# A change to a kernel

A Trainium2 kernel in raw Bass. Each change is traced through the code before it is run; then its result is given, and at the end why.

## The inputs

From the reference program:

~~~python
D_MODEL = 1024
BATCH = 1
SEQ = 1024
DEPTH = 1
N_META = 16
EPS = 1e-6
N_BRANCH = 4
POOL_WINDOWS = (2, 4, 8, 16)
POOL_GROUP = 64
POOL_W = POOL_GROUP * 4
MLA_HEADS = 8
QK_NOPE = 64
QK_ROPE = 32
V_DIM = 64
Q_RANK = 256
KV_RANK = 128
ROPE_THETA = 10000.0
MLA_W = MLA_HEADS * V_DIM
Q_BLOCK = 128
CONF_W = 256
CONF_K = 31
SC_W = 256
SC_K = 3
IN_SPLITS = (POOL_W, POOL_W,
             Q_RANK, KV_RANK, QK_ROPE, MLA_W,
             2 * CONF_W, CONF_W,
             3 * SC_W, SC_W,
             N_BRANCH * D_MODEL)
IN_W = sum(IN_SPLITS)
N_MEM = 256
D_MIX = D_MODEL
ML_HEADS = 4
ML_DH = D_MIX // 2 // ML_HEADS
ML_W = ML_HEADS * ML_DH
ML_CHUNK = 64
CONV_W = 4
FX_HEADS = 8
FX_DH = (D_MIX - ML_W) // FX_HEADS
FX_W = FX_HEADS * FX_DH
X_HEADS = 4
X_DH = D_MODEL // X_HEADS
D_FF = 4 * D_MODEL
IN_SIZES = (2 * ML_W, ML_W, ML_W, ML_HEADS, ML_HEADS, FX_W, FX_W, FX_W, FX_HEADS)
IN_COLS = 4 * ML_W + 2 * ML_HEADS + 3 * FX_W + FX_HEADS
def setup_inputs(seed=0):
    out = dict(first_inputs(seed))
    for name, value in second_inputs(seed + 1).items():
        if name != "x":
            out[name + "_2"] = value
    return out
def setup_inputs(seed=0):
    import zlib
    import numpy as np
    out = dict(_drawn_inputs(seed))
    spreads = {}
    factors = {'gate_bias': 8.0,
     'q_norm_g': 8.0,
     'kv_norm_g': 8.0,
     'conf_dw_b': 4.3,
     'conf_ln_g': 2.965,
     'conf_ln_b': 7.571,
     'ml_conv_b_2': 8.0,
     'ml_b_i_2': 64.0,
     'ml_b_f_2': 42.072,
     'fx_b_f_2': 34.928,
     'ln_x_2': 6.886,
     'ln_mem_2': 4.911}
    for name, (base, spread) in spreads.items():
        noise = np.random.default_rng([zlib.crc32(name.encode()), seed]).standard_normal(out[name].shape)
        drawn = base * np.exp(spread * noise) if base else spread * noise
        out[name] = __import__('jax').numpy.asarray(drawn.astype(out[name].dtype))
    for name, factor in factors.items():
        out[name] = (out[name] * factor).astype(out[name].dtype)
    return out
~~~

## The kernel

This version passes the check below. Parts that the changes do not touch are left out, as marked.

~~~python
from contextlib import ExitStack, contextmanager
import numpy as np
import concourse.bass as bass
from concourse import mybir
F32 = mybir.dt.float32
F32R = mybir.dt.float32r
ALU = mybir.AluOpType
ACT = mybir.ActivationFunctionType
AX = mybir.AxisListType
ds = bass.ds
P = 128
D = 1024
KT = D // P
S = 1024
ST = S // P
META = 16
L = META + S
A_PITCH = S + 64
HB = 512
# ... lines 20 to 94 left out
def ml_width(s):
    tb, sb = ML_STEPS[s]
    first = max(sb * P, tb * HB)
    return first, (tb + 1) * HB - first
# ... lines 99 to 188 left out
        n0 = self.n
# ... lines 190 to 193 left out
def block_kernel(nc, x_d, meta_d, units_d, blocks_d, vecs_d, grows_d, consts_d, rope_d, poolw_d, mem_d, out_d):
# ... lines 195 to 207 left out
    with ctx:
# ... lines 209 to 214 left out
        A_hi = sb("A_hi", [P, KT, A_PITCH], F32R)[:, :, A_PITCH - L:A_PITCH]
        A_lo = sb("A_lo", [P, KT, A_PITCH], F32R)[:, :, A_PITCH - L:A_PITCH]
        w_base = nc.sbuf_base
        w_raw = sb("w_raw", [P, 2, 1024])
        w_hi = sb("w_hi", [P, 2, 1024], F32R)
        w_lo = sb("w_lo", [P, 2, 1024], F32R)
# ... lines 221 to 253 left out
        cq_hi = ar("cq_hi", 32768, [P, 2, S], F32R)
        cq_lo = ar("cq_lo", 40960, [P, 2, S], F32R)
        ckv_hi = ar("ckv_hi", 49152, [P, L], F32R)
        ckv_lo = ar("ckv_lo", 53312, [P, L], F32R)
        rope = ar("rope", 57472, [P, L])
        mx_k = ar("mx_k", 61696, [P, 2, S + 64])[:, :, 64 - META:S + 64]
        mx_p = ar("mx_p", 70400, [P, 2912])
        mx_vs = ar("mx_vs", 82176, [P, 2, 10, P], F32R)
        mx_o = ar("mx_o", 92416, [P, S])
# ... lines 263 to 270 left out
        cq_raw = ar("cq_raw", 61632, [P, 2, S])
        ckv_raw = ar("ckv_raw", 70848, [P, L])
        cq_sq = ar("cq_sq", 0, [P, 2, S])
        ckv_sq = ar("ckv_sq", 8192, [P, L])
        diag = ar("diag", 12352, [P, ST, P])
        diag_meta = ar("diag_meta", 16448, [P, META])
        zc = ar("zc", 33024, [P, 2, 30 + L])
        c_gate = ar("c_gate", 41600, [P, 2, L])
# ... lines 279 to 286 left out
        sc_c = ar("sc_c", 0, [P, 2, L])
        sc_u = ar("sc_u", 8320, [P, 2, L])
# ... lines 289 to 292 left out
        pv = ar("pv", 0, [P, 2, L])
        win_a = ar("win_a", 8320, [P, L])
        win_b = ar("win_b", 12480, [P, L])
# ... lines 296 to 348 left out
        A_raw = nc.alloc_sbuf_tensor_at("A_lo_raw", [P, KT, A_PITCH], F32, offset=a_lo_base)[:, :, A_PITCH - L:A_PITCH]
        A_high = nc.alloc_sbuf_tensor_at("A_hi_raw", [P, KT, A_PITCH], F32, offset=a_base)[:, :, A_PITCH - L:A_PITCH]
# ... lines 351 to 379 left out
        ps = ctx.enter_context(nc.psum_tensor("ps", [P, 8, HB], F32))
        def pair(k):
            return ps[:, 2 * k:2 * k + 2, :]
        def quad(k):
            return ps[:, 4 * k:4 * k + 4, 0:L // 4]
# ... lines 385 to 387 left out
        w_hi_ready, w_lo_ready, unit_done = sem("w_hi_ready"), sem("w_lo_ready"), sem("unit_done")
        settled = sem("settled")
        act_chain, dve_chain = sem("act_chain"), sem("dve_chain")
        consts_in, meta_in, late_in, x_in = sem("consts_in"), sem("meta_in"), sem("late_in"), [sem(f"x_in{c}") for c in range(4)]
# ... lines 392 to 397 left out
        st_sq, st_col, st_std, st_diag, st_bc, cq_f, cq_h, cq_l = (sem(f"cq_{k}") for k in
            ("sq", "col", "std", "diag", "bc", "f", "h", "l"))
        kr_ready = sem("kr_ready")
        mx = {k: sem(f"mx_{k}") for k in ("fd", "zeros", "q", "k", "meta", "v", "sc", "nm", "p", "t", "ph", "pl", "vh", "vl", "ml", "pv", "o",
# ... lines 402 to 419 left out
        ml = {k: sem(f"ml_{k}") for k in ("negm", "fd", "z", "conv", "qh", "ql", "sc", "mask", "decay", "pT", "num", "h1", "sq",
                                          "ss", "std", "h2", "hT", "out")}
        xa = {k: sem(f"xa_{k}") for k in ("k", "fd", "hi", "lo", "sc", "nm", "p", "pn", "t", "th", "tl", "o", "out")}
# ... lines 423 to 439 left out
        def _(sp):
# ... lines 441 to 443 left out
            def fx_loads():
# ... lines 445 to 466 left out
                def next_load(n):
                    sp.wait_ge(w_lo_ready, n - 1)
# ... lines 469 to 501 left out
            def mx_loads():
                n0 = FIRST["mla_heads"]
                def next_load(n):
                    sp.wait_ge(w_lo_ready, n - 1)
# ... lines 506 to 520 left out
            def gb_first_loads(n0, units, pool_in):
# ... lines 522 to 532 left out
                for u in range(units):
                    sp.wait_ge(w_lo_ready, n0 + u - 1)
# ... lines 535 to 589 left out
            for name, iterations, widths in SEGMENTS:
# ... lines 591 to 595 left out
                elif name == "conf_in":
                    for n in range(n0 + 4, n0 + 6):
                        sp.wait_ge(w_lo_ready, n - 1)
# ... lines 599 to 601 left out
                elif name == "w_o":
                    gb_loads()
                    for u in range(8):
                        sp.wait_ge(w_lo_ready, n0 + u - 1)
# ... lines 606 to 608 left out
                elif name == "w_out":
                    for n in range(n0 + 2, n0 + 8):
                        sp.wait_ge(w_lo_ready, n - 1)
# ... lines 612 to 616 left out
                elif iterations == 1:
                    for u, width in enumerate(widths):
                        if n0 + u >= 2:
                            sp.wait_ge(w_lo_ready, n0 + u - 1)
                        load(n0 + u, (n0 + u) % 2, width)
                else:
                    with sp.Fori(0, iterations) as i:
                        for u, width in enumerate(widths):
                            sp.wait_ge(w_lo_ready, i * len(widths) + (n0 + u - 1))
# ... lines 626 to 638 left out
            sp.wait_ge(w_lo_ready, UNITS)
# ... lines 640 to 690 left out
        def _(pool):
            def low(n, slot):
                pool.wait_ge(w_hi_ready, n + 1)
                nc.gpsimd.tensor_tensor(w_lo[:, slot, :], w_raw[:, slot, :], w_hi[:, slot, :].bitcast(F32),
                                        ALU.subtract).then_inc(w_lo_ready, 1)
# ... lines 696 to 704 left out
            def low_held(n, e_hi, e_lo, count):
                for u in range(count):
                    pool.wait_ge(w_hi_ready, n + u + 1)
                    nc.gpsimd.tensor_tensor(e_lo[:, u, :], w_raw[:, (n + u) % 2, :], e_hi[:, u, :].bitcast(F32),
                                            ALU.subtract).then_inc(w_lo_ready, 1)
# ... lines 710 to 751 left out
            first = FIRST["sc_in"]
            lows(n0 + 10, first + 2)
# ... lines 754 to 756 left out
            low(first + 2, first % 2)
            token_sum(2)
            token_sum(3)
            low(first + 3, (first + 1) % 2)
            token_sum(4)
            token_low(0)
            low(first + 4, first % 2)
            token_sum(5)
            token_low(1)
            low(first + 5, (first + 1) % 2)
            token_sum(6)
            token_sum(7)
            low(first + 6, first % 2)
            token_sum(8)
            token_sum(9)
            low(first + 7, (first + 1) % 2)
            token_low(2)
            low(first + 8, first % 2)
            token_low(3)
            lows(first + 9, first + 12)
            lows(first + 12, a)
# ... lines 778 to 789 left out
            def normalised(h, lows_done):
# ... lines 791 to 793 left out
                pool.wait_ge(w_lo_ready, lows_done)
# ... lines 795 to 868 left out
        def _(pe):
            def passes(outs, slot, off, kts, m, hi, lo, step=P, first=True, final=True):
                last = None
                for j, k in enumerate(kts):
                    o = off + j * step
                    for q, (w, v) in enumerate(((w_hi, hi), (w_hi, lo), (w_lo, hi))):
                        for out, cols in outs:
                            last = nc.tensor.matmul(out, w[:, slot, o:o + m], v[:, k, cols] if k is not None else v[:, cols],
                                                    start=(first and j == 0 and q == 0),
                                                    stop=(final and j == len(kts) - 1 and q == 2))
                return last
            def halves(k, rows=slice(0, P), off=META):
                return [(ps[rows, 2 * k, :], slice(off, off + HB)), (ps[rows, 2 * k + 1, :], slice(off + HB, off + S))]
            def unit(n, slot, k):
                pe.wait_ge(w_lo_ready, n + 1)
                passes(halves(k), slot, 0, range(KT), P, A_hi, A_lo).then_inc(unit_done, 1)
            def unit_meta(n, slot, k):
                pe.wait_ge(w_lo_ready, n + 1)
                q = L // 4
                passes([(ps[:, 4 * k + c, 0:q], slice(c * q, (c + 1) * q)) for c in range(4)], slot, 0, range(KT), P,
# ... lines 889 to 908 left out
            def lead_in(c0, n0, units, pairs=(0, 1), half=1):
                cols = slice(META + half * HB, META + (half + 1) * HB)
                def work(o):
# ... lines 912 to 914 left out
                    for u in range(units):
                        if o == 4:
                            pe.wait_ge(w_lo_ready, n0 + u + 1)
                        for k in range(2 * (o - 4), 2 * (o - 4) + 2):
                            for q, (w, v) in enumerate(((w_hi, A_hi), (w_hi, A_lo), (w_lo, A_hi))):
# ... lines 920 to 922 left out
            def lead_out(name, n0, units, pairs=(0, 1), half=0):
                pe.wait_ge(s_norm["lo"], NORM_END[name])
                for u in range(units):
                    passes(halves(pairs[u])[half:half + 1], (n0 + u) % 2, 0, range(KT), P, A_hi, A_lo).then_inc(unit_done, 1)
            def sweep_unit(n, slot, kp, hi, lo, off, tiles=TILES, free=None, signal=True, bank=0, low=None):
                pe.wait_ge(w_lo_ready, n + 1)
                last = None
                for o, t in enumerate(tiles):
# ... lines 931 to 936 left out
                    for j, q in parts:
                        k, (v, w) = 2 * kp + j, ((hi, w_hi), (hi, w_lo), (lo, w_hi))[q]
# ... lines 939 to 945 left out
            def sweep_tiles(n, e_hi, e_lo, hi, lo, off, free, then=None, two=False):
                held = [(e_hi, e_lo, kp) for kp in range(4)]
                if two:
                    held[2:] = [(w_hi, w_lo, n % 2), (w_hi, w_lo, (n + 1) % 2)]
                for o, t in enumerate(TILES):
                    free(o)
                    tok = slice(off + t * P, off + (t + 1) * P)
                    for kp, (wh, wl, slot) in enumerate(held):
                        if o == 0:
                            pe.wait_ge(w_lo_ready, n + kp + 1)
# ... lines 956 to 961 left out
                            last.then_inc(unit_done, 1)
                    if o + 1 < ST:
                        last.then_inc(bank_done, 1)
                    if then is not None:
                        then(o)
            pe.wait_ge(consts_in, 32)
            pe.wait_ge(s_norm["xn"], 1)
            for j in range(KT):
                last = nc.tensor.transpose(ps[:, 4, j * META:(j + 1) * META], pre_t[1][0:META, 0, j * P:(j + 1) * P],
                                           ident[0:META, 0:META])
            last.then_inc(s_norm["tr"], 1)
            n0 = FIRST["mla_in"]
            lead = lead_in(1, n0, 2, (2, 3), half=0)
            for t in range(ST):
                pe.wait_ge(s_norm["xn"], t + 2)
                if t >= 2:
                    pe.wait_ge(s_norm["lo"], t)
                transposes(lambda j: pre_t[1][:, (t + 1) % 2, j * P:(j + 1) * P],
                           lambda j: ps[:, 2 * (t % 2) + j // 4, (j % 4) * P:(j % 4 + 1) * P], KT).then_inc(s_norm["tr"], 1)
                lead(t)
            lead_out("pre", n0, 2, (2, 3), half=1)
            unit_meta(n0 + 2, n0 % 2, 0)
            pe.wait_ge(st_sq, 1)
            for b in range(ST):
                for t in range(2):
                    last = nc.tensor.matmul(ps[:, 5, 32 + b:33 + b], cq_sq[:, t, b * P:(b + 1) * P], ones[:, 0:1],
                                            start=(t == 0), stop=(t == 1))
            last.then_inc(st_col, 1)
            pe.wait_ge(w_lo_ready, n0 + 4)
            outs = halves(3)
            slot = (n0 + 3) % 2
            passes(outs, slot, 0, range(0, 4), P, A_hi, A_lo, final=False)
            pe.wait_ge(in_evac, 3)
            pe.wait_ge(st_diag, 1)
# ... lines 996 to 1008 stand in the diff
                pe.wait_ge(w_lo_ready, n + 1)
                last = passes([(ps[:, bank, :], slice(hb * HB, hb * HB + HB))], n % 2, 256 * e, range(2), P, cq_hi, cq_lo)
                last.then_inc(*((unit_done, 1) if e and hb else (mx["fd"], 1)))
            pe.wait_ge(st_diag, 2)
            for hb in range(2):
                nc.tensor.matmul(ps[:, hb, :], ones, diag[:, 4 * hb:4 * hb + 4, :], start=True, stop=True)
            nc.tensor.matmul(ps[:, 5, 64:64 + META], ones[0:META, :], diag_meta[0:META, :], start=True, stop=True).then_inc(st_bc, 1)
            def mx_key(h, bank):
                n, e = n0 + 2 * (h // 2), h % 2
                pe.wait_ge(w_lo_ready, n + 1)
                for hb in (1, 0):
                    o, cols = 512 + 128 * e + 64 * (1 - hb), slice(META + hb * HB, META + hb * HB + HB)
                    for x, (w, v) in enumerate(((w_hi, ckv_hi), (w_hi, ckv_lo), (w_lo, ckv_hi))):
                        last = nc.tensor.matmul(ps[:, bank, :], w[:, n % 2, o:o + P], v[:, cols], start=(hb == 1 and x == 0),
                                                stop=(hb == 0 and x == 2))
                last.then_inc(mx["fd"], 1)
            def mx_value(i, hb, bank):
                n = n0 + 2 * i
                pe.wait_ge(w_lo_ready, n + 1)
                for b in range(4):
                    cols = slice(META + (4 * hb + b) * P, META + (4 * hb + b + 1) * P)
                    for x, (v, w) in enumerate(((ckv_hi, w_hi), (ckv_hi, w_lo), (ckv_lo, w_hi))):
                        last = nc.tensor.matmul(ps[:, bank, b * P:(b + 1) * P], v[:, cols], w[:, n % 2, 832:960],
                                                start=(x == 0), stop=(x == 2))
                last.then_inc(mx["fd"], 1)
            def mx_gate(i, hb, part):
                n = n0 + 2 * i + 1
                if part == 0:
                    pe.wait_ge(w_lo_ready, n + 1)
                cols = slice(META + hb * HB, META + hb * HB + HB)
                for x in range(12 * part, 12 * part + 12):
                    k = x // 3
                    w, v = ((w_hi, A_hi), (w_hi, A_lo), (w_lo, A_hi))[x % 3]
                    last = nc.tensor.matmul(ps[:, 7, :], w[:, n % 2, k * P:(k + 1) * P], v[:, k, cols], start=(x == 0), stop=(x == 23))
                if part:
                    last.then_inc(*((unit_done, 1) if hb else (mx["fd"], 1)))
            def mx_fill(h, s):
                i, none = h // 2, lambda: None
                def key():
                    mx_key(h + 1, 1)
                def query(hb, bank, ready=None):
                    def work():
                        if ready is not None:
                            pe.wait_ge(*ready)
                        mx_query(h + 1, hb, bank)
# ... lines 1054 to 1076 left out
            def mx_scores(h, s):
# ... lines 1078 to 1086 left out
                for ab in range(2):
# ... lines 1088 to 1099 left out
                    for at_, c, w in parts:
                        x, y = max(at_, d), min(at_ + w, d + P)
                        last = nc.tensor.matmul(flat[:, at_:at_ + w], mx_q[:, e, qs], mx_k[:, e, c:c + w], start=True, stop=x >= y)
                        if x < y:
                            last = nc.tensor.matmul(flat[:, x:y], mx_ident[:, :], mx_future[:, x - d:y - d], start=False, stop=True)
                    if ab == 0 and j == 3:
                        last = nc.tensor.matmul(ps[:, 1, 400:400 + META], mx_q[:, e, (qb + 1) * P:(qb + 2) * P], mx_k[:, e, 0:META],
# ... lines 1107 to 1118 left out
                        pe.wait_ge(mx["pl"], g - 1)
                    at_ = [base + 2 * c * P, base + n + 48 + 2 * c * P]
                    at_ += [at_[0] + P, at_[1] + P] if c < j else [at_[1] + P, base + n]
                    for x, o in enumerate(at_):
                        last = nc.tensor.transpose(ps[:, 4 + g % 2, x * P:(x + 1) * P], mx_p[:, o:o + P], ident)
                    last.then_inc(mx["t"], 1)
            def mx_row_turn(h):
                g, e = MX_CHUNKS * h + 10, h % 2
                pe.wait_ge(mx["pl"], g - 1)
                pe.wait_ge(mx["inv"], h + 1)
                nc.tensor.transpose(ps[0:ST, 4 + g % 2, 0:P], stat[:, 16 + 8 * e:24 + 8 * e], ident).then_inc(mx["t"], 1)
            def mx_values(h, s):
                k, e, j = 4 * h + s, h % 2, MX_J[s]
                pe.wait_ge(mx["pl"], MX_CHUNKS * h + MX_FIRST[s] + j + 1)
                if s == 0:
                    pe.wait_ge(mx["vl"], h + 1)
                    pe.wait_ge(mx["ml"], 2 * h + 2)
                if k == 0:
                    pe.wait_ge(mx["meta"], 2)
                if k >= 1:
                    pe.wait_ge(mx["o"], k)
                r0 = (k % 2) * 256
                whole = [(kb, t) for kb in range(2 * j + 1) for t in (mx_th, mx_tl)]
                for x, (kb, t) in enumerate(whole[:1] + [(kb, t) for kb in ("own", "meta_a", "meta_b") for t in (mx_th, mx_tl)] + whole[1:]):
                    end = MX_T_AT[j] + j
                    if kb == "own":
                        v, w, out = mx_vs[:, e, 2 * j + 1, :], t[:, end, 256:384], ps[:, 6, r0 + P:r0 + 256]
                    elif kb == "meta_a":
                        v, w, out = mx_vs[:, e, 8, :], t[:, end, 384:512], ps[:, 6, r0:r0 + P]
                    elif kb == "meta_b":
                        v, w, out = mx_vs[:, e, 9, :], t[:, end, 384:512], ps[:, 6, r0 + P:r0 + 256]
                    else:
                        cols = slice((kb % 2) * 256, (kb % 2) * 256 + 256)
                        v, w, out = mx_vs[:, e, kb, :], t[:, MX_T_AT[j] + kb // 2, cols], ps[:, 6, r0:r0 + 256]
# ... lines 1153 to 1163 stand in the diff
                for x, (v, w) in enumerate(((ckv_hi, w_hi), (ckv_hi, w_lo), (ckv_lo, w_hi))):
                    nc.tensor.matmul(ps[0:64, 1, h * META:(h + 1) * META], w[:, slot, h * 64:(h + 1) * 64], v[:, 0:META],
                                     start=(x == 0), stop=(x == 2))
            for x, (v, w) in enumerate(((ckv_hi, w_hi), (ckv_hi, w_lo), (ckv_lo, w_hi))):
                last = nc.tensor.matmul(ps[0:META, 6, :], v[:, 0:META], w[:, slot, HB:2 * HB], start=(x == 0), stop=(x == 2))
            last.then_inc(unit_done, 1)
            mx_value(0, 0, 4)
            mx_value(0, 1, 5)
            mx_scores(0, 0)
            mx_query(1, 0, 7)
            for h in range(HEADS):
                for s in range(4):
                    j = MX_J[s]
                    behind_scores, at_end = mx_fill(h, s)
                    mx_turn(h, s, range(0, min(2, j + 1)))
                    if s < 3:
                        mx_scores(h, s + 1)
                    elif h + 1 < HEADS:
                        mx_scores(h + 1, 0)
                    if j >= 2:
                        mx_turn(h, s, (2,))
                    behind_scores()
                    if s or h:
                        mx_values(*((h, s - 1) if s else (h - 1, 3)))
                    if j >= 3:
                        mx_turn(h, s, (3,))
                    if s == 3:
                        mx_row_turn(h)
                    at_end()
            mx_values(7, 3)
            pe.wait_ge(mx["sil"], 8)
            pe.wait_ge(mx["pl"], MX_CHUNKS * HEADS)
            n0 = FIRST["conf_in"]
            for u in range(6):
# ... lines 1198 to 1206 left out
            def gates(b, kts, hi, lo, after_first=None, before_product=None, banks=None):
                n0 = FIRST[f"gates_{b}"]
                def four_tiles(i):
                    for h in range(2):
# ... lines 1211 to 1217 left out
                        pe.wait_ge(w_lo_ready, i * 6 + (n0 + u + 1))
# ... lines 1219 to 1222 left out
                        for e in range(2):
                            pe.wait_ge(g_mul, i * 4 + (GATED[b] + 2 * h + e + 1))
                            last = passes(halves(2 + e, off=0), (n0 + u) % 2, e * kts * P, range(kts), P, hi, lo)
# ... lines 1226 to 1325 left out
            def pool_products():
                pe.wait_ge(late_in, 32)
# ... lines 1328 to 1368 left out
            def first_qk(ks):
                cols = slice(META + HB, META + 2 * HB)
                for k in ks:
                    for q, (w, v) in enumerate(((w_hi, A_hi), (w_hi, A_lo), (w_lo, A_hi))):
                        nc.tensor.matmul(ps[:, 3, :], w[:, (n0 + 1) % 2, k * P:(k + 1) * P], v[:, k, cols],
                                         start=(k == 0 and q == 0), stop=(k == KT - 1 and q == 2))
            for o in range(5, ST):
                ln1_tile(o)
                ln1_lead(o)
                if o == 5:
                    pe.wait_ge(y_cp, 2 * ST)
                    pe.wait_ge(w_lo_ready, n0 + 2)
# ... lines 1381 to 1407 left out
            def ml_fill(p):
                m, part = p // 2, p % 2
                n, hb = n0 + m // 2, m % 2
                if part == 0:
                    if hb == 0:
                        pe.wait_ge(w_lo_ready, n + 1)
# ... lines 1414 to 1418 left out
                for x in range(12 * part, 12 * part + 12):
                    k = x // 3
                    w, v = ((w_hi, A_hi), (w_hi, A_lo), (w_lo, A_hi))[x % 3]
                    last = nc.tensor.matmul(ps[:, 4 + m % 2, :], w[:, n % 2, k * P:(k + 1) * P], v[:, k, cols],
                                            start=(x == 0), stop=(x == 23))
                if part:
                    last.then_inc(*((unit_done, 1) if hb else (ml["fd"], 1)))
# ... lines 1426 to 1483 left out
            def fx_half(m, bank, lo, hi):
                u, hb = m // 2, m % 2
                if lo == 0:
                    pe.wait_ge(w_lo_ready, n0 + u + 1)
# ... lines 1488 to 1490 left out
                for x in range(lo, hi):
                    k, q = x // 3, x % 3
                    w, v = ((w_hi, A_hi), (w_hi, A_lo), (w_lo, A_hi))[q]
# ... lines 1494 to 1555 left out
            def fx_fill(piece):
                if piece <= FX_FILL:
                    fx_half(3 + piece // 2, 7, 12 * (piece % 2), 12 * (piece % 2) + 12)
                else:
                    q = piece - FX_FILL - 1
                    n = FIRST["x_k"] + q
                    pe.wait_ge(w_lo_ready, n + 1)
# ... lines 1563 to 1567 left out
                    for x in range(24):
                        k = x // 3
                        w, v = ((w_hi, mem_hi_a), (w_hi, mem_lo_a), (w_lo, mem_hi_a))[x % 3]
# ... lines 1571 to 1615 left out
            def xv_part(n, mt, a, bank, lo, hi):
                for x in range(lo, hi):
                    j = x // 3
                    v, w = ((mem_hi_x, w_hi), (mem_hi_x, w_lo), (mem_lo_x, w_hi))[x % 3]
# ... lines 1620 to 1623 left out
            for u in range(6):
                if u == 4:
                    pe.wait_ge(xa["lo"], 1)
                pe.wait_ge(w_lo_ready, n0 + u + 1)
# ... lines 1628 to 1632 left out
            def xq_part(m, lo, hi):
                h, f, dt = m // 4, m // 2 % 2, m % 2
                n = n0 + 2 * h + dt
                if lo == 0:
                    pe.wait_ge(w_lo_ready, n + 1)
# ... lines 1638 to 1641 left out
                for x in range(lo, hi):
                    k = x // 3
                    w, v = ((w_hi, A_hi), (w_hi, A_lo), (w_lo, A_hi))[x % 3]
                    last = nc.tensor.matmul(ps[:, 4 + m % 2, :], w[:, n % 2, k * P:(k + 1) * P], v[:, k, xa_tokens(f, META)],
                                            start=(x == 0), stop=(x == 23))
                if hi == 24:
                    last.then_inc(*((unit_done, 1) if f else (xa["fd"], 1)))
            def xfill(g, part):
# ... lines 1650 to 1653 left out
                elif t < 6:
                    a, mt = (t - 2) // 2, t % 2
                    if part == 0 and mt == 0:
                        pe.wait_ge(w_lo_ready, n0 + 8 + a + 1)
# ... lines 1658 to 1761 left out
        def _(act):
            chain = Chain(act, act_chain)
            fn = nc.scalar.activation
            def feed(n, slot, half):
                act.wait_ge(w_landed[slot], (half + 1) * 16)
                fn(w_hi[:, slot, :], w_raw[:, slot, :], ACT.Copy).then_inc(w_hi_ready, 1)
            def feed_held(n, e_hi, count=2):
                for u in range(count):
                    act.wait_ge(w_landed[(n + u) % 2], ((n + u) // 2 + 1) * 16)
                    fn(e_hi[:, u, :], w_raw[:, (n + u) % 2, :], ACT.Copy).then_inc(w_hi_ready, 1)
# ... lines 1772 to 1785 left out
            def after(n_first, i, per, u):
                n = n_first + u
                if isinstance(i, int):
                    n += i * per
                    if n + 2 < UNITS:
                        act.wait_ge(unit_done, n + 1)
                        feed(n + 2, n % 2, (n + 2) // 2)
                else:
                    act.wait_ge(unit_done, i * per + (n + 1))
                    feed(i * per + (n + 2), n % 2, i * (per // 2) + (n + 2) // 2)
# ... lines 1796 to 1831 left out
            act.dma_start(consts[:, :, :], consts_d).then_inc(consts_in, 16)
            for c in range(4):
                act.dma_start(X[:, 2 * c:2 * c + 2, :], x_t[:, 2 * c:2 * c + 2, :]).then_inc(x_in[c], 16)
            act.dma_start(pool_w[:, :, :], poolw_d).then_inc(late_in, 16)
            act.dma_start(rope[:, :], rope_d).then_inc(late_in, 16)
            feed(0, 0, 0)
            feed(1, 1, 0)
            act.wait_ge(meta_in, 16)
            act.wait_ge(consts_in, 32)
            chain(fn(pre_t[2][0:META, :], meta_x[0:META, :], ACT.Square, accum_out=stat[0:META, 16:17]))
            fn(stat[0:META, 17:18], stat[0:META, 16:17], ACT.Sqrt, scale=1.0 / D, bias=vec("eps", rows=slice(0, META)))\
                .then_inc(s_norm["std"], 1)
            for t in range(ST + 1):
                if t < ST:
                    act.wait_ge(x_in[t // 2], 16)
                    chain(fn(pre_t[2][:, :], X[:, t, :], ACT.Square, accum_out=stat[:, t:t + 1]))
                    fn(stat[:, 8 + t:9 + t], stat[:, t:t + 1], ACT.Sqrt, scale=1.0 / D, bias=vec("eps")).then_inc(s_norm["std"], 1)
                act.wait_ge(s_norm["tr"], t + 1)
                if t == 0:
                    fn(A_hi[:, :, 0:META], ps[:, 4, 0:KT * META].rearrange("p (a b) -> p a b", b=META), ACT.Copy)\
                        .then_inc(s_norm["hi"], 1)
                else:
                    fn(A_hi[:, :, META + (t - 1) * P:META + t * P], pair((t - 1) % 2).rearrange("p a (b c) -> p (a b) c", c=P),
                       ACT.Copy).then_inc(s_norm["hi"], 1)
            n0 = FIRST["mla_in"]
            act.wait_ge(s_norm["lo"], ST + 1)
            for u in range(2):
                done(n0, 0, 4, u)
                fn(cq_raw[:, u, :], pair(2 + u), ACT.Identity).then_inc(in_evac, 1)
                after(n0, 0, 4, u)
            act.wait_ge(in_evac, 2)
            fn(cq_sq[:, :, :], cq_raw[:, :, :], ACT.Square).then_inc(st_sq, 1)
            act.wait_ge(st_col, 1)
            fn(stat[:, 32:40], ps[:, 5, 32:40], ACT.Sqrt, scale=1.0 / 256, bias=vec("eps")).then_inc(st_std, 1)
            fn(quarters(ckv_raw[:, :]), quad(0), ACT.Identity).then_inc(in_evac, 1)
# ... lines 1867 to 1879 stand in the diff
            def mx_key_take(h, bank):
                e = h % 2
                act.wait_ge(mx["fd"], MX_FILLED["key", h])
                for hb in range(2):
                    fn(mx_k[0:64, e, META + hb * HB:META + (hb + 1) * HB], ps[64 * hb:64 * hb + 64, bank, :], ACT.Copy).then_inc(mx["k"], 1)
                act.wait_ge(mx["meta"], 1)
                fn(mx_k[0:64, e, 0:META], mx_km[0:64, h * META:(h + 1) * META], ACT.Copy).then_inc(mx["k"], 1)
            def mx_value_take(i, hb, bank):
                act.wait_ge(mx["fd"], MX_FILLED["value", i, hb])
                if i:
                    act.wait_ge(mx["vl"], 2 * i)
                fn(mx_vraw[:, 4 * hb:4 * hb + 4, :], ps[:, bank, :].rearrange("p (a b) -> p a b", b=P), ACT.Identity).then_inc(mx["v"], 1)
            def mx_value_high(h):
                c, e = 64 * (h % 2), h % 2
                act.wait_ge(mx["v"], 2 * (h // 2) + 2)
                act.wait_ge(mx["meta"], 2)
                act.wait_ge(mx["zeros"], 1)
                if h >= 2:
                    act.wait_ge(mx["pv"], 4 * (h - 1))
                fn(mx_vs[:, e, 0:ST, c:c + 64], mx_vraw[:, :, c:c + 64], ACT.Copy).then_inc(mx["vh"], 1)
                for ab, r0 in enumerate((0, 32)):
                    fn(mx_vs[r0:r0 + META, e, 8 + ab, c:c + 64], mx_vm[0:META, 64 * h:64 * h + 64], ACT.Copy).then_inc(mx["vh"], 1)
            def mx_silu(i, hb):
                if hb:
                    act.wait_ge(unit_done, n0 + 2 * i + 2)
                else:
                    act.wait_ge(mx["fd"], MX_FILLED["gate", i])
                    if i:
                        act.wait_ge(mx["out"], i)
                fn(mx_sil[:, hb * HB:(hb + 1) * HB], ps[:, 7, :], ACT.Silu).then_inc(mx["sil"], 1)
            def mx_high(i):
                act.wait_ge(mx["g"], i + 1)
                if i == 2:
                    act.wait_ge(mx["vl"], HEADS)
                fn(mla_hi[:, i, :], mx_sil[:, :], ACT.Copy).then_inc(mx["hi"], 1)
            def mx_early(h, s):
# ... lines 1916 to 1921 left out
                if s == 1 and odd:
                    mx_silu(i, 0 if i == 3 else 1)
                    if i < 3:
                        after(n0, 0, 8, 2 * i + 1)
                if s == 2 and not odd and i:
                    mx_high(i - 1)
                if s == 3 and not odd:
                    if i < 3:
                        mx_silu(i, 0)
                    after(n0, 0, 8, 2 * i)
                if s == 3 and odd:
                    if i < 3:
                        mx_value_take(i + 1, 0, 7)
                    else:
                        mx_silu(3, 1)
                        after(n0, 0, 8, 7)
# ... lines 1938 to 1978 left out
            after(m0, 0, 1, 0)
# ... lines 1980 to 1982 left out
            for h in range(HEADS):
                for s in range(4):
# ... lines 1985 to 2000 left out
                    if k == 0:
                        act.wait_ge(kr_ready, 2)
                        for band in (slice(64, 96), slice(96, 128)):
                            fn(mx_k[band, 1, :], mx_k[band, 0, :], ACT.Copy).then_inc(mx["k"], 1)
            mx_high(3)
            n0 = FIRST["conf_in"]
            for u in range(6):
# ... lines 2008 to 2014 left out
                after(n0, 0, 6, u)
# ... lines 2016 to 2018 left out
            def gates(b, branch, after_first=None, before_last=None):
                n0 = FIRST[f"gates_{b}"]
                sigs = (sig, sig_mla)
                def four_tiles(i):
                    for h in range(2):
                        for e in range(2):
# ... lines 2025 to 2030 left out
                            after(n0, i, 6, u)
# ... lines 2032 to 2035 left out
                        after(n0, i, 6, 3 * h + 2)
# ... lines 2037 to 2051 left out
            for u in range(8):
# ... lines 2053 to 2057 left out
                after(n0, 0, 8, u)
# ... lines 2059 to 2098 left out
            for t in range(2):
# ... lines 2100 to 2102 left out
                after(n0, 0, 4, t)
# ... lines 2104 to 2135 left out
            def split_hi(src, ready, tiles=range(KT)):
                for k in tiles:
                    ready(k)
                    fn(A_hi[:, k, META:L], src[:, k, :], ACT.Copy).then_inc(sp_hi, 1)
# ... lines 2140 to 2165 left out
            act.dma_start(post_g[:, :], grows_d[1:2, :].to_broadcast([P, D])).then_inc(late_in, 16)
# ... lines 2167 to 2175 left out
            for kp in range(2):
                after(n0, 0, 8, kp)
# ... lines 2178 to 2200 left out
            after(n0, 0, 1, 0)
# ... lines 2202 to 2210 left out
            for u in range(2):
                done(n0, 0, 2, u)
                fn(qz[:, u, 3:3 + S], pair(1 + u), ACT.Identity).then_inc(ml["z"], 1)
                after(n0, 0, 2, u)
# ... lines 2215 to 2232 left out
            after(n0, 0, 4, 0)
            ml_silu(0, 1)
            for kp in range(1, 3):
                after(n0, 0, 4, kp)
# ... lines 2237 to 2244 left out
            after(n0, 0, 4, 3)
            act.wait_ge(r_new, 3)
            n0 = FIRST["ml_heads"]
            def ml_take(m):
# ... lines 2249 to 2252 left out
                else:
                    act.wait_ge(ml["fd"], m // 2 + 1)
# ... lines 2255 to 2260 left out
                if hb:
                    after(n0, 0, 10, m // 2)
# ... lines 2263 to 2309 left out
            def fx_values():
                for kp in range(3):
                    after(n0, 0, 4, kp)
# ... lines 2313 to 2315 left out
                after(n0, 0, 4, 3)
# ... lines 2317 to 2416 left out
            for u in range(2):
                after(n0, 0, 8, u)
# ... lines 2419 to 2430 left out
            for u in range(6):
                after(n0, 0, 6, u)
# ... lines 2433 to 2438 left out
            def xq_high(m):
# ... lines 2440 to 2442 left out
                else:
                    act.wait_ge(xa["fd"], 2 * h + dt + 1)
# ... lines 2445 to 2447 left out
                if f:
                    after(n0, 0, 10, 2 * h + dt)
# ... lines 2450 to 2478 left out
            for g in range(32):
# ... lines 2480 to 2482 left out
                if (h, t) == (3, 6):
                    act.wait_ge(unit_done, n0 + 10)
                    fn(x_vh[:, 0, :, :], ps[:, 4:6, 0:256], ACT.Copy).then_inc(xa["hi"], 1)
                    after(n0, 0, 10, 9)
# ... lines 2487 to 2489 left out
                if (h, t) == (3, 4):
                    after(n0, 0, 10, 8)
# ... lines 2492 to 2500 left out
            for u in range(2):
                after(n0, 0, 8, u)
# ... lines 2503 to 2629 left out
        def _(dve):
# ... lines 2631 to 2665 left out
                    dve.wait_ge(s_norm["std"], 1)
                    chain(v.reciprocal(stat[0:META, 17:18], stat[0:META, 17:18]))
                    v.scalar_tensor_tensor(xn[0:META, 0, :], meta_x[0:META, :], stat[0:META, 17:18], g[0:META, :],
                                           ALU.mult, ALU.mult).then_inc(s_norm["xn"], 1)
                nt = t + 1
                if nt < ST:
                    dve.wait_ge(s_norm["std"], nt + 2)
                    chain(v.reciprocal(stat[:, 8 + nt:9 + nt], stat[:, 8 + nt:9 + nt]))
                    if nt >= 1:
                        dve.wait_ge(s_norm["tr"], nt)
                    v.scalar_tensor_tensor(xn[:, (nt + 1) % 2, :], X[:, nt, :], stat[:, 8 + nt:9 + nt], g[:, :],
                                           ALU.mult, ALU.mult).then_inc(s_norm["xn"], 1)
                dve.wait_ge(s_norm["hi"], t + 2)
                if t < 0:
                    v.tensor_tensor(A_lo[:, :, 0:META], ps[:, 4, 0:KT * META].rearrange("p (a b) -> p a b", b=META),
                                    A_hi[:, :, 0:META].bitcast(F32), ALU.subtract).then_inc(s_norm["lo"], 1)
                else:
                    cols = slice(META + t * P, META + (t + 1) * P)
                    v.tensor_tensor(A_lo[:, :, cols], pair(t % 2).rearrange("p a (b c) -> p (a b) c", c=P),
                                    A_hi[:, :, cols].bitcast(F32), ALU.subtract).then_inc(s_norm["lo"], 1)
            n0 = FIRST["mla_in"]
            r64, r96 = slice(64, 96), slice(96, 128)
            def rotary(dst_of, src_of, tmp, rope_cols):
                chain(v.tensor_tensor(tmp[r64, 0:rope_cols.stop - rope_cols.start], src_of(r96), rope[r96, rope_cols], ALU.mult))
                chain(v.tensor_tensor(dst_of, src_of(r64), rope[r64, rope_cols], ALU.mult))
                return v.tensor_tensor(dst_of, dst_of, tmp[r64, 0:rope_cols.stop - rope_cols.start], ALU.add)
            id_b = ident.rearrange("p (a c) -> p a c", a=1).to_broadcast([P, ST, P])
            def diagonal(dst, c):
                return v.tensor_tensor(dst, id_b, stat[:, c:c + 8].rearrange("p (a b) -> p a b", b=1).to_broadcast([P, ST, P]),
                                       ALU.mult)
            dve.wait_ge(st_std, 1)
            chain(v.reciprocal(stat[:, 32:40], stat[:, 32:40]))
            diagonal(diag[:, :, :], 32).then_inc(st_diag, 1)
            dve.wait_ge(st_bc, 1)
# ... lines 2700 to 2723 stand in the diff
                i, e = h // 2, h % 2
                cols = slice(hb * HB, hb * HB + HB)
                if e and hb:
                    dve.wait_ge(unit_done, n0 + 2 * i + 1)
                else:
                    dve.wait_ge(mx["fd"], MX_FILLED["query", h, hb])
                v.scalar_tensor_tensor(mx_q[:, e, cols], ps[:, bank, :], 96 ** -0.5, rope[:, META + cols.start:META + cols.stop],
                                       ALU.mult, ALU.mult).then_inc(mx["q"], 1)
            def mx_meta_low(h):
                c, e = 64 * (h % 2), h % 2
                for x, r0 in enumerate((0, 32)):
                    dve.wait_ge(mx["vh"], 3 * h + x + 2)
                    v.tensor_tensor(mx_vs[r0:r0 + META, e, 8 + x, 64 - c:128 - c], mx_vm[0:META, 64 * h:64 * h + 64],
                                    mx_vs[0:META, e, 8, c:c + 64].bitcast(F32), ALU.subtract).then_inc(mx["ml"], 1)
            def mx_scores_of(j, ab):
                n = (2 * j + ab + 1) * P + (0 if (j, ab) == (3, 1) else META)
                return ps[:, 2 * ab:2 * ab + 2, :].rearrange("p a b -> p (a b)")[:, 0:n] if n > HB else ps[:, 2 * ab, 0:n]
            def mx_maximum(h, s, ab):
                k, e, j = 4 * h + s, h % 2, MX_J[s]
                c = 64 + 8 * e + 2 * j + ab
                dve.wait_ge(mx["sc"], 2 * k + ab + 1)
                if (j, ab) == (3, 0):
                    chain(v.tensor_reduce(stat[:, 32 + e:33 + e], ps[:, 1, 400:400 + META], AX.X, ALU.max, negate=True))
                if (j, ab) == (3, 1):
                    chain(v.tensor_reduce(stat[:, 34 + e:35 + e], mx_scores_of(j, ab), AX.X, ALU.max, negate=True))
                    v.tensor_tensor(stat[:, c:c + 1], stat[:, 32 + e:33 + e], stat[:, 34 + e:35 + e], ALU.min).then_inc(mx["nm"], 1)
                else:
                    v.tensor_reduce(stat[:, c:c + 1], mx_scores_of(j, ab), AX.X, ALU.max, negate=True).then_inc(mx["nm"], 1)
            def mx_turned_low(h, s, cs):
                j = MX_J[s]
                for c in cs:
                    g, o = MX_CHUNKS * h + MX_FIRST[s] + c, MX_T_AT[j] + c
                    dve.wait_ge(mx["ph"], 10 * h + MX_FIRST[s] + c + 1)
                    v.tensor_tensor(mx_tl[:, o, :], ps[:, 4 + g % 2, :], mx_th[:, o, :].bitcast(F32), ALU.subtract).then_inc(mx["pl"], 1)
            def mx_take(h, s):
# ... lines 2759 to 2763 left out
                v.tensor_tensor(mx_o[own, j * 256:j * 256 + 256], ps[own, 6, r0:r0 + 256], mx_low[own, k % 2, :], ALU.add)\
# ... lines 2765 to 2772 left out
            def mx_gated(i):
                dve.wait_ge(mx["si"], i + 1)
                dve.wait_ge(mx["o"], 8 * i + 8)
                v.tensor_tensor(mx_sil[:, :], mx_sil[:, :], mx_o[:, :], ALU.mult).then_inc(mx["g"], 1)
# ... lines 2777 to 2783 left out
            dve.wait_ge(cq_l, 2)
# ... lines 2785 to 2830 left out
            for t in range(2):
                dve.wait_ge(unit_done, n0 + 3 + t)
                v.tensor_tensor(quarters(zc[:, t, 30:30 + L]), quad(t), quarters(c_gate[:, t, :]), ALU.mult).then_inc(cz, 1)
# ... lines 2834 to 2844 left out
            def gates(b, first, kind, before_last=None):
                n0 = FIRST[f"gates_{b}"]
                if first:
# ... lines 2848 to 2941 left out
            def wadd(dst, src, lag, first, rows=slice(0, P)):
                chain(v.tensor_tensor(dst[rows, first:L], src[rows, first:L], src[rows, first - lag:L - lag], ALU.add))
            def pool_mean(t):
                return v.scalar_tensor_tensor(pool_p[:, t, :], win_a[:, META:L], vec("pool_inv", t), pv[:, t, META:L],
# ... lines 2946 to 2948 left out
            chain(v.tensor_copy(win_a[q64, META:L], win_b[q64, META:L]))
# ... lines 2950 to 3005 left out
                    v.tensor_tensor(G22[:, part, :], G22[:, part, :], G12[:, part, :], ALU.add).then_inc(ff["add"], 1)
# ... lines 3007 to 3015 left out
            def split_lo_tile(key, src, k):
                dve.wait_ge(sp_hi, SPLIT[key] + k + 1)
                v.tensor_tensor(A_lo[:, k, META:L], src[:, k, :], A_hi[:, k, META:L].bitcast(F32), ALU.subtract)\
# ... lines 3019 to 3032 left out
            chain(v.tensor_copy(win_a[0:64, META:L], win_b[0:64, META:L]))
# ... lines 3034 to 3095 left out
            dve.wait_ge(late_in, 48)
# ... lines 3097 to 3519 left out
                    v.tensor_tensor(Q22[:, part, :], Q22[:, part, :], Q12[:, part, :], ALU.add).then_inc(ff["add"], 1)
# ... lines 3521 to 3546 left out
            for n in range(FF_N):
# ... lines 3548 to 3561 left out
                first, second = m % 2 == 0, m % 2 == 1
# ... lines 3563 to 3572 left out
                if first and j == 4:
# ... lines 3574 to 3583 left out
                if first and j == 6:
# ... lines 3585 to 3596 left out
                if first and j == 6:
# ... lines 3598 to 3628 left out
        for hb in range(2):
# ... lines 3630 to 3755 left out
def _rope():
    f = np.float32
    inv = (f(1.0) / (f(10000.0) ** (np.arange(0, 32, 2, dtype=f) / f(32)))).astype(f)
    ang = np.arange(L, dtype=f)[None, :] * inv[:, None]
    cos, sin = np.cos(ang).astype(f), np.sin(ang).astype(f)
    t = np.ones((P, L), f)
# ... lines 3762 to 3764 left out
def kernel(**inputs):
# ... lines 3766 to 3772 left out
    arrays = {
# ... lines 3774 to 3781 left out
        "rope": _rope(),
# ... lines 3783 to 3791 left out
~~~

## The check

Each version is built for the chip and then run in the instruction-level simulator with its race detector on. The run must end, and the outputs must be finite and agree with the reference within bounds. A version can fail by a data race, a semaphore race, a deadlock, NaN or inf, wrong values, a read of memory that it has not written, or a refusal by the build. The simulator fills memory that was never written with NaN and refuses most reads of bytes that still belong to an earlier tile. The race detector takes semaphore waits and drains, with what follows from them, as order. Queue order serves between TensorE's matmuls and transposes, except in the row-tile case below; on another engine it does not order a compute instruction's write after an earlier compute instruction's read, whatever the distance. It also counts as data races, when nothing orders them, two engines on one PSUM bank and 32-partition quadrant, reads included; two matmuls from different row tiles of one tiling mode into one bank and quadrant; and two Pool instructions in which different Q7 cores both read or both write the same 16 partitions, the cores being counted from each operand's start partition. A wait on an engine's compute instruction covers its earlier compute instructions. Most reads of SBUF or PSUM bytes last written under another tensor's name are refused, padding included.

## Change 1, to the kernel above

~~~diff
--- before.py
+++ after.py
@@ -996,13 +996,14 @@
             for hb in range(2):
                 last = nc.tensor.matmul(ps[:, 2 + hb, :], ones, diag[:, 4 * hb:4 * hb + 4, :], start=True, stop=True)
             last.then_inc(st_bc, 1)
-            passes(outs, slot, 4 * P, range(4, KT), P, A_hi, A_lo, first=False)
-            passes([(ps[:, 5, 0:META], slice(0, META))], slot, 0, range(KT), P, A_hi, A_lo).then_inc(unit_done, 1)
             pe.wait_ge(st_sq, 2)
             for b in range(ST):
                 nc.tensor.matmul(ps[:, 5, 40 + b:41 + b], ckv_sq[:, META + b * P:META + (b + 1) * P], ones[:, 0:1],
                                  start=True, stop=True)
             nc.tensor.matmul(ps[0:META, 5, 48:49], ckv_sq[:, 0:META], ones[:, 0:1], start=True, stop=True).then_inc(st_col, 1)
+            passes(outs, slot, 4 * P, range(4, KT), P, A_hi, A_lo, first=False)
+            pe.wait_ge(st_std, 3)
+            passes([(ps[:, 5, 0:META], slice(0, META))], slot, 0, range(KT), P, A_hi, A_lo).then_inc(unit_done, 1)
             m0, n0 = FIRST["mla_meta"], FIRST["mla_heads"]
             def mx_query(h, hb, bank):
                 n, e = n0 + 2 * (h // 2), h % 2
@@ -1153,11 +1154,19 @@
                     last = nc.tensor.matmul(out, v, w, start=(x == 0), stop=(x == len(whole) + 5))
                 last.then_inc(mx["pv"], 1)
             pe.wait_ge(cq_l, 1)
-            mx_query(0, 0, 2)
-            mx_query(0, 1, 3)
+            pe.wait_ge(w_hi_ready, n0 + 1)
+            for x, (w, a) in enumerate(((w_hi, cq_hi), (w_hi, cq_lo), (w_lo, cq_hi))):
+                if x == 2:
+                    pe.wait_ge(w_lo_ready, n0 + 1)
+                for hb in range(2):
+                    for k in range(2):
+                        last = nc.tensor.matmul(ps[:, 2 + hb, :], w[:, n0 % 2, k * P:(k + 1) * P], a[:, k, hb * HB:(hb + 1) * HB],
+                                                start=(x == 0 and k == 0), stop=(x == 2 and k == 1))
+                    if x == 2:
+                        last.then_inc(mx["fd"], 1)
             pe.wait_ge(cq_l, 2)
+            mx_key(0, 0)
             pe.wait_ge(kr_ready, 1)
-            mx_key(0, 0)
             pe.wait_ge(w_lo_ready, m0 + 1)
             slot = m0 % 2
             for h in range(HEADS):
@@ -1867,13 +1876,13 @@
             after(n0, 0, 4, 2)
             act.wait_ge(in_evac, 3)
             fn(ckv_sq[:, :], ckv_raw[:, :], ACT.Square).then_inc(st_sq, 1)
-            act.wait_ge(cq_f, 1)
-            fn(cq_hi[:, :, :], cq_raw[:, :, :], ACT.Copy).then_inc(cq_h, 1)
-            after(n0, 0, 4, 3)
             act.wait_ge(st_col, 2)
             fn(stat[:, 40:48], ps[:, 5, 40:48], ACT.Sqrt, scale=1.0 / 128, bias=vec("eps")).then_inc(st_std, 1)
             fn(stat[0:META, 48:49], ps[0:META, 5, 48:49], ACT.Sqrt, scale=1.0 / 128, bias=vec("eps", rows=slice(0, META)))\
                 .then_inc(st_std, 1)
+            act.wait_ge(cq_f, 1)
+            fn(cq_hi[:, :, :], cq_raw[:, :, :], ACT.Copy).then_inc(cq_h, 1)
+            after(n0, 0, 4, 3)
             act.wait_ge(cq_f, 2)
             fn(ckv_hi[:, :], ckv_raw[:, :], ACT.Copy).then_inc(cq_h, 1)
             m0, n0 = FIRST["mla_meta"], FIRST["mla_heads"]
@@ -2700,24 +2709,26 @@
             bc = pair(1).rearrange("p a b -> p (a b)")
             chain(v.scalar_tensor_tensor(cq_raw[:, 0, :], cq_raw[:, 0, :], vec("q_g", 0), bc, ALU.mult, ALU.mult))
             v.scalar_tensor_tensor(cq_raw[:, 1, :], cq_raw[:, 1, :], vec("q_g", 1), bc, ALU.mult, ALU.mult).then_inc(cq_f, 1)
-            dve.wait_ge(cq_h, 1)
-            v.tensor_tensor(cq_lo[:, :, :], cq_raw[:, :, :], cq_hi[:, :, :].bitcast(F32), ALU.subtract).then_inc(cq_l, 1)
-            dve.wait_ge(unit_done, n0 + 4)
-            dve.wait_ge(late_in, 32)
-            chain(rotary(mx_k[r64, 0, META:L], lambda r: ps[r, 6:8, :], mx_o, slice(META, L)))
             dve.wait_ge(st_std, 3)
             chain(v.reciprocal(stat[:, 40:48], stat[:, 40:48]))
             chain(v.reciprocal(stat[0:META, 48:49], stat[0:META, 48:49]))
             chain(v.tensor_scalar(diag_meta[0:META, :], ident[0:META, 0:META], stat[0:META, 48:49], None, ALU.mult))
             diagonal(diag[:, :, :], 40).then_inc(st_diag, 1)
+            dve.wait_ge(cq_h, 1)
+            v.tensor_tensor(cq_lo[:, :, :], cq_raw[:, :, :], cq_hi[:, :, :].bitcast(F32), ALU.subtract).then_inc(cq_l, 1)
+            dve.wait_ge(unit_done, n0 + 4)
+            dve.wait_ge(late_in, 32)
+            chain(v.tensor_tensor(mx_o[r64, :], ps[r96, 6:8, :], rope[r96, META:L], ALU.mult))
+            chain(v.tensor_tensor(mx_k[r64, 0, META:L], ps[r64, 6:8, :], rope[r64, META:L], ALU.mult))
             dve.wait_ge(st_bc, 2)
             chain(v.scalar_tensor_tensor(ckv_raw[:, 0:META], ckv_raw[:, 0:META], vec("kv_g"), ps[:, 5, 64:64 + META], ALU.mult, ALU.mult))
             v.scalar_tensor_tensor(ckv_raw[:, META:L], ckv_raw[:, META:L], vec("kv_g"), pair(0).rearrange("p a b -> p (a b)"),
                                    ALU.mult, ALU.mult).then_inc(cq_f, 1)
+            chain(v.tensor_tensor(mx_k[r64, 0, META:L], mx_k[r64, 0, META:L], mx_o[r64, :], ALU.add))
+            dve.wait_ge(cq_h, 2)
+            v.tensor_tensor(ckv_lo[:, :], ckv_raw[:, :], ckv_hi[:, :].bitcast(F32), ALU.subtract).then_inc(cq_l, 1)
             chain(rotary(mx_k[r64, 0, 0:META], lambda r: ps[r, 5, 0:META], mx_o, slice(0, META)))
             dve.sem_inc(kr_ready, 1)
-            dve.wait_ge(cq_h, 2)
-            v.tensor_tensor(ckv_lo[:, :], ckv_raw[:, :], ckv_hi[:, :].bitcast(F32), ALU.subtract).then_inc(cq_l, 1)
             v.tensor_copy(mx_k[r96, 0, :], mx_k[r64, 0, :]).then_inc(kr_ready, 1)
             n0 = FIRST["mla_heads"]
             def mx_query_take(h, hb, bank):
~~~

### Trace

1. The hunks, in order.
   - PE, first hunk: the ckv column sums (bank 5, columns 40:49, `st_col`) move ahead of the second half of the unit in banks 6 and 7. The 16-column pass into bank 5 goes behind a new `pe.wait_ge(st_std, 3)`.
   - PE, second hunk: `mx_query(0, 0, 2)` and `mx_query(0, 1, 3)` become one loop over banks 2 and 3 with a `w_hi_ready` wait. `mx_key(0, 0)` moves above `kr_ready`.
   - ACT: the two ckv `Sqrt`s move above the `cq_hi` copy and `after(n0, 0, 4, 3)`.
   - DVE: the `stat[:, 40:48]` work moves above `cq_lo`. The large rotary is split, with its add after the kv scaling. `ckv_lo` moves above the meta rotary and `kr_ready`.

2. Do the new waits form a cycle?
   - PE increments `st_col` to 2 after `st_diag` 1 and `st_sq` 2. ACT gives `st_sq` 2 just before it waits for `st_col` 2, and DVE gave `st_diag` 1 earlier.
   - ACT then takes `st_std` from 1 to 3. PE, having run the bank 6 and 7 passes, meets `st_std` 3 and increments `unit_done`.
   - DVE waits `st_bc` 1, which PE increments before `st_sq` 2. It writes `cq_raw`, gives `cq_f` 1, waits `st_std` 3 and gives `st_diag` 2.
   - ACT takes `cq_f` 1, gives `cq_h` 1, and in `after(n0, 0, 4, 3)` waits on `unit_done`, which needs only `st_std` 3.
   - DVE waits `cq_h` 1, then `unit_done`, then `st_bc` 2, and PE needs only `st_diag` 2 for that. Each wait is met by an earlier line.

3. Bank 5 in the first hunk. ACT reads columns 40:48 and 48:49 after `st_col` 2, while PE goes on. PE's next matmuls are `passes(outs, ...)` with `outs = halves(3)`, banks 6 and 7 only. Could the meta pass into bank 5 meet those reads? `pe.wait_ge(st_std, 3)` stands before it, and value 3 is reached only when both `Sqrt`s have incremented. The `start=True` of that pass clears bits of the whole bank; the PSUM page of the Trainium skill says it clears bits and not data, and the sums have been read anyway. Earlier, ACT's read of columns 32:40 precedes `st_std` 1, then `st_diag` 1, which PE has waited for.

4. The open accumulation in banks 6 and 7. The first half ran with `final=False`; between the halves PE writes banks 2, 3 and 5 only. No `start` falls in banks 6 or 7, so `first=False` continues the sums, with k running 4 to 7 and `off` 4 * P as before. That group survives.

5. Diagonals. DVE overwrites `diag` with the second set after `dve.wait_ge(st_bc, 1)`, which covers PE's read of the first. `stat[:, 40:49]` comes from ACT under `st_std` 3; the reciprocals and `diag_meta` are chained. PE reads `diag` after `st_diag` 2, an increment on the last of these DVE instructions. Banks 0 and 1, which PE then writes, held the ckv result; ACT's evacuation is covered by `pe.wait_ge(in_evac, 3)`. PE's write at columns 64:80 of bank 5 follows its own meta pass, and DVE's reads of bank 5 wait for `st_bc` 2. During that write DVE may read `ps[r, 6:8, :]`: other banks.

6. Is `cq_raw` still whole for its readers? `mx_k` at 61696 lies over `cq_raw` at 61632, so `mx_k[r64, 0, META:L]` overwrites `cq_raw` bytes. The last readers are the `cq_hi` copy, closed by `dve.wait_ge(cq_h, 1)`, and `cq_lo` on DVE itself. Between `cq_lo` and the `mx_k` write stands the chained write of `mx_o[r64, :]`. The `Chain` class is left out; if its wait covers the instruction just issued, it covers the earlier `cq_lo` as well, and the removed `rotary` had the same first chained step. ACT's later write of `mx_k[0:64, ...]` follows `mx["fd"]` from PE, which follows `cq_l` 1.

7. The split rotary. Operands: `mx_o[r64, :]` 32 x 1024, `ps[r96, 6:8, :]` 32 x 2 x 512, `rope[r96, META:L]`, exactly what `rotary` expanded to. Two products are chained; the two kv scalings touch only `ckv_raw`, bytes 70848 to 75008, apart from `mx_o` at 92416 and from `mx_k`, which ends at 70400. The add then reads both products, both SBUF inputs starting in quadrant 2. It is chained before the meta rotary reuses `mx_o[r64, 0:16]`. No two SBUF tensor inputs start in different quadrants here. Values equal the old ones.

8. `ckv_lo` waits `cq_h` 2, which ACT gives after `cq_f` 2, so `ckv_raw` and `ckv_hi` are ready. The meta rotary reads bank 5 columns 0:16 afterwards. What can PE do then, past `cq_l` 2? Only `mx_key(0, 0)`, into bank 0. DVE's read of `pair(0)` precedes `cq_f` 2 and hence `cq_l` 2, so bank 0 is free. Writes to banks 1, 6, 4 and 5 come after `pe.wait_ge(kr_ready, 1)`, and `dve.sem_inc(kr_ready, 1)` follows the chained meta rotary. Bank 5's late read is therefore closed by that wait.

9. ACT's `mx_key_take` can run while DVE still copies the rope rows into 96:128. It writes partitions 0:64, DVE 64:96 and then 96:128 of `mx_k`. Disjoint. ACT's copy of both bands into slot 1 waits `kr_ready` 2, whose increment sits on the final `tensor_copy`; both source pieces were chained. The waits at the head of `mx_scores` are left out; DVE's `mx["q"]` increments still come after all of DVE's own rope writes.

10. The query loop.
   - At x = 0, bank 2 gets k = 0 with `start`, then k = 1; bank 3 likewise. At x = 1 both accumulate `cq_lo`. At x = 2 both take `w_lo`, `stop` at k = 1, and one `mx["fd"]` increment each: two in all, bank 2 then bank 3, as `mx_query` gave with e = 0. The groups sit in different banks, so neither `start` clears the other's bits.
   - The columns `k * P` equal `256 * 0 + j * P`, and `cq` columns equal `hb * HB`.
   - Banks 2 and 3 were last read by DVE's `bc`, before `cq_l` 1.

11. Does `w_hi_ready >= n0 + 1` mean the right weights? Only ACT increments it, once per unit, in order. The unit order is `mla_in` 4, `mla_meta`, `mla_heads`, as `unit_done` runs, so `after(n0, 0, 4, 3)` feeds this unit. The slot is `n0 % 2`. Pool only reads `w_hi` there, and `w_lo` is first read at x = 2 after `w_lo_ready`. Overwriting that slot waits for its own `unit_done`. The feed needs `unit_done` of the last `mla_in` unit, which PE gave earlier, so no stall. The name `a` is local to the PE body and shadows no printed use.

12. Weighing. No printed place leaves an access open. The riskiest is the meta pass into bank 5 behind ACT's moved reads, closed by `pe.wait_ge(st_std, 3)`; next is `mx_key(0, 0)` into bank 0 before `kr_ready`, closed by `pe.wait_ge(cq_l, 2)`. What remains is the left-out Pool code and `mx_scores`. The forecast is that the version passes.

Verdict before the run: it passes the check (chance of passing: 87 in 100).

### Result

The version passed the check. It also gave the right result on a Trainium2 chip.

## Why change 1 passed

A near version failed with a data race:

~~~text
PsumBankConflict: PSUM bank conflict (core 0): PE WRITE(ps) and the earlier Activation READ(ps) both use PSUM bank 5, partitions 0-31, and nothing orders them: the earlier instruction is Activation instruction #50 and engine PE is only synchronized with Activation instructions through #48.
Prior Instruction I-15976 : ACT Activation out=[dt.float32@stat_set+48:[[96, 16], [1, 1]]] in=[dt.float32@ps_set+2608:[[4096, 16], [1, 1]], dt.float32@vecs_set+159:[[160, 16], [1, 1]], 0.0078125, 0] func=ActivationFunctionType.Sqrt  update:S[cq_std]++1
[cut]
~~~

From that version to this one:

~~~diff
--- before.py
+++ after.py
@@ -1003,4 +1003,5 @@
             nc.tensor.matmul(ps[0:META, 5, 48:49], ckv_sq[:, 0:META], ones[:, 0:1], start=True, stop=True).then_inc(st_col, 1)
             passes(outs, slot, 4 * P, range(4, KT), P, A_hi, A_lo, first=False)
+            pe.wait_ge(st_std, 3)
             passes([(ps[:, 5, 0:META], slice(0, META))], slot, 0, range(KT), P, A_hi, A_lo).then_inc(unit_done, 1)
             m0, n0 = FIRST["mla_meta"], FIRST["mla_heads"]
~~~

The tightest place is PSUM bank 5. PE now puts the ckv column sums in columns 40:49 and gives `st_col`. ACT's two `Sqrt`s then read them while PE goes on. PE runs the second half of `outs`, in banks 6 and 7, then writes `ps[:, 5, 0:META]`. The columns differ, but the check counts two engines on one bank and 32-partition quadrant as a conflict. The PSUM page likewise says different columns still collide.

`pe.wait_ge(st_std, 3)` closes this. The cq `Sqrt` gives 1 and the two ckv `Sqrt`s give 2 and 3, so the pass starts after both reads.

The near version lacks only that line. Its message names PE's write against ACT #50, which reads `ps_set+2608`: 2608 = 5 × 512 + 48, column 48 of bank 5, the META `Sqrt`. PE was ordered only through #48, likely the `Square` that gives `st_sq` 2.

The earlier kernel needed no such wait: the 16-column pass preceded the sums, and PE's next bank 5 write followed `pe.wait_ge(st_diag, 2)`, which DVE gives after `st_std` 3.

The new wait makes no cycle. ACT's `Sqrt`s now stand ahead of `cq_f` 1 and `after(n0, 0, 4, 3)`, so `st_std` 3 needs no `unit_done` from the pass that waits for it.

The trace in hindsight. The forecast was right. Step 3 decided it: it asked whether the meta pass could meet ACT's reads and closed that with the very line the near version lacks. Step 2 showed that the wait makes no cycle. Step 6 leaned on the left-out `Chain` class, step 9 left the head of `mx_scores` open, and step 11 took "Only ACT increments it" from the printed lines alone. The pass shows no fault reported at these places under the check; the right result on the chip was a separate run.

To carry over. When a PSUM write is moved behind a matmul whose result another engine reads from the same bank and quadrant, look for a wait on that reader's completion before the write, even at other columns, and check that the reader's increment does not itself depend on the waiting pass.
